# A change to a kernel

A Trainium2 kernel in Tile for eight cores. Each change is traced through the code before it is run; then its result is given, and at the end why.

## The inputs

From the reference program:

~~~python
D_MODEL = 2048
BATCH = 1
SEQ = 256
DEPTH = 2
CONV_CH = 512
CONV_K = 31
SC_CH = 512
SC_K = 3
N_HEADS = 12
HEAD_DIM = 64
ATT_W = N_HEADS * HEAD_DIM
DIL_GROUPS = ((128, 1), (512, 4), (2048, 16))
HEADS_PER_GROUP = N_HEADS // len(DIL_GROUPS)
ATT_OUT = HEADS_PER_GROUP * HEAD_DIM
Q_BLOCK = 64
N_BRANCH = 3
D_FF = -(-8 * D_MODEL // (3 * 256)) * 256
N_IN = 2 * CONV_CH + 3 * SC_CH + 3 * ATT_W + N_BRANCH * D_MODEL
NORM_EPS = 1e-6
LN_EPS = 1e-5
NEG = -1e30
kernel_name = "hybrid_gated_conformer_shortconv_dilated_alibi_encoder"
_drawn_inputs = setup_float32
def setup_float32(seed: int = 0) -> dict:
    key = jax.random.key(0)
    ks = jax.random.split(key, 20)
    def nrm(k, shape, fan_in):
        return jax.random.normal(k, shape, jnp.float32) * (fan_in ** -0.5)
    def gain(k, shape):
        return 1.0 + 0.02 * jax.random.normal(k, shape, jnp.float32)
    def small(k, shape):
        return 0.02 * jax.random.normal(k, shape, jnp.float32)
    return {
        "x": jax.random.normal(ks[0], (BATCH, SEQ, D_MODEL), jnp.float32),
        "norm1_g": gain(ks[1], (DEPTH, D_MODEL)),
        "w_in": nrm(ks[2], (DEPTH, D_MODEL, N_IN), D_MODEL),
        "b_gate": small(ks[3], (DEPTH, N_BRANCH * D_MODEL)),
        "conv_a_w": nrm(ks[4], (DEPTH, CONV_K, CONV_CH), CONV_K),
        "conv_a_b": small(ks[5], (DEPTH, CONV_CH)),
        "ln_a_g": gain(ks[6], (DEPTH, CONV_CH)),
        "ln_a_b": small(ks[7], (DEPTH, CONV_CH)),
        "w_a_out": nrm(ks[8], (DEPTH, CONV_CH, D_MODEL), CONV_CH),
        "conv_b_w": nrm(ks[9], (DEPTH, SC_K, SC_CH), SC_K),
        "w_b_out": nrm(ks[10], (DEPTH, SC_CH, D_MODEL), SC_CH),
        "w_c_out": nrm(ks[11], (DEPTH, ATT_OUT, D_MODEL), ATT_OUT),
        "w_o": nrm(ks[12], (DEPTH, D_MODEL, D_MODEL), D_MODEL),
        "norm2_g": gain(ks[13], (DEPTH, D_MODEL)),
        "w_ffn_gate": nrm(ks[14], (DEPTH, D_MODEL, D_FF), D_MODEL),
        "w_ffn_up": nrm(ks[15], (DEPTH, D_MODEL, D_FF), D_MODEL),
        "w_ffn_down": nrm(ks[16], (DEPTH, D_FF, D_MODEL), D_FF),
        "final_g": gain(ks[17], (D_MODEL,)),
    }
def setup_float32(seed=0):
    import zlib
    import numpy as np
    out = dict(_drawn_inputs(seed))
    spreads = {}
    factors = {'b_gate': 8.0,
     'conv_a_b': 3.246,
     'ln_a_g': 5.185,
     'ln_a_b': 6.511,
     'norm2_g': 3.019,
     'final_g': 2.826}
    for name, (base, spread) in spreads.items():
        noise = np.random.default_rng([zlib.crc32(name.encode()), seed]).standard_normal(out[name].shape)
        drawn = base * np.exp(spread * noise) if base else spread * noise
        out[name] = __import__('jax').numpy.asarray(drawn.astype(out[name].dtype))
    for name, factor in factors.items():
        out[name] = (out[name] * factor).astype(out[name].dtype)
    return out
def setup_inputs():
    return {k: jnp.asarray(v).astype(jnp.bfloat16) for k, v in setup_float32(0).items()}
~~~

## The kernel

This version passes the check below. Parts that the changes do not touch are left out, as marked.

~~~python
import numpy as np
import concourse.bass as bass
from concourse import mybir
BF = mybir.dt.bfloat16
F32 = mybir.dt.float32
AF = mybir.ActivationFunctionType
OP = mybir.AluOpType
AX = mybir.AxisListType
G8 = [list(range(8))]
D, S, DFF = 2048, 256, 5632
NH, HD = 12, 64
NEG = -1e30
INFLIGHT = 3
def input_shard_spec():
    return {}
def _tables():
    slopes = (2.0 ** (-8.0 * np.arange(1, NH + 1) / NH)).astype(np.float32)
    bias = np.full((8, 128, 512), NEG, np.float32)
    blk = np.zeros((8, 128, 2), np.float32)
    sel = np.zeros((8, 128, 256), np.float32)
    msk = np.zeros((8, 128, 1), np.float32)
    i = np.arange(128)
    for r in range(8):
# ... lines 24 to 33 left out
        blk[r, 64:, 1 - par] = 1.0
        top = 0 if par == 0 else 1
        sel[r, :, top * 128 : top * 128 + 64] = 1.0
        sel[r, :, (1 - top) * 128 + 64 : (1 - top) * 128 + 128] = 1.0
        msk[r, :64, 0] = 1.0 if par == 0 else 0.0
        msk[r, 64:, 0] = 0.0 if par == 0 else 1.0
    const = np.concatenate([blk, sel, msk, bias], axis=2)
    return const.astype(np.float32)
PACE = {0: {'EE1': 1, 'EE2': 2, 'st': 1, 'br1': 1, 'br2': 2, 'br0': 2, 'm0': 0, 'm1': 1, 'm2': 0, 'x': (1, 1, 1, 9), 'sx': 0,
            'f0': 2, 'f1': 2, 'f2': 1, 'f3': 1, 'f4': 0, 'f5': 3, 'd0': 2, 'd1': 2, 'sd': 0},
        1: {'EE1': 2, 'EE2': 2, 'st': 2, 'br1': 1, 'br2': 1, 'br0': 1, 'm0': 0, 'm1': 1, 'm2': 0, 'x': (1, 1, 1, 7), 'sx': 1,
            'f0': 3, 'f1': 2, 'f2': 1, 'f3': 0, 'f4': 0, 'f5': 0}}
def kernel(tc, ins, outs):
    nc = tc.nc
    out = outs[0]
    V, A, P, T = nc.vector, nc.scalar, nc.gpsimd, nc.tensor
    pid = nc.partition_id()
    par = pid % 2
    j = pid // 2
    q4 = pid // 4
    ctab = nc.inline_tensor(_tables(), name="ctab")
    itab = nc.inline_tensor(np.eye(128, dtype=np.float32), name="itab")
    import contextlib
    es = contextlib.ExitStack()
    cst = es.enter_context(tc.sbuf_pool(name="cst", bufs=1))
    wp = es.enter_context(tc.sbuf_pool(name="wp", bufs=1))
    sb = es.enter_context(tc.sbuf_pool(name="sb", bufs=1))
    rot = es.enter_context(tc.sbuf_pool(name="rot", bufs=2))
    ps = es.enter_context(tc.psum_pool(name="ps", bufs=1))
    es.enter_context(tc.manual_schedule(engines={mybir.EngineType.PE, mybir.EngineType.SP, mybir.EngineType.DVE, mybir.EngineType.Activation, mybir.EngineType.Pool}))
    def mmps(name="mm"):
        return ps.tile([128, 512], F32, name=name, tag="mm", bufs=5)
    def aux(name="aux", dt=F32, w=512):
        return ps.tile([128, w], dt, name=name, tag="aux", bufs=3)
    loads, smalls, LQ = [], [], []
    def wload(o, i, gate=None):
        ins_ = nc.sync.dma_start(out=o, in_=i)
        dep = mybir.DependencyInfo(mybir.DependencyClass.Sync, mybir.DependencyReason.DATA)
        if gate is not None:
            tc.add_manual_dep(ins_.ins, gate.ins.name, dep, reason="pace")
        if len(loads) >= INFLIGHT + 5:
            tc.add_manual_dep(ins_.ins, loads[-INFLIGHT].ins.name, dep, reason="pace")
        loads.append(ins_)
        for _ in range(min(3, len(smalls))):
            o_, i_ = smalls.pop(0)
            nc.sync.dma_start(out=o_, in_=i_)
    def pump(n, gate=None):
        for i in range(n):
            LQ.pop(0)(gate if i == 0 else None)
    def small(o, i):
        smalls.append((o, i))
    warm = cst.tile([128, 1], F32, name="warm")
    V.memset(warm[:], 0.0)
    identf = cst.tile([128, 128], F32, name="identf")
    A.dma_start(out=identf[:], in_=itab[:, :])
    prmA_ = cst.tile([34, 144], BF, name="prmA")
    prmA = prmA_[:, 0:128]
    A.dma_start(out=prmA[0:16, :], in_=ins["norm1_g"][0].rearrange("(k p) -> k p", p=128))
    A.activation(warm[:], warm[:], AF.Tanh)
    warmw = sb.tile([128, 256], BF, name="warmw", tag="fT0")
# ... lines 94 to 97 left out
    prmB_ = cst.tile([74, 144], BF, name="prmB")
    prmB = prmB_[:, 0:128]
    choff = par * 256 + j * 64
    def dup(row0, n, src):
        nc.sync.dma_start(prmB[row0 : row0 + n, :].rearrange("r (o c) -> r o c", o=2),
              src.rearrange("r (o c) -> r o c", o=1).to_broadcast([n, 2, 64]))
    ct = cst.tile([128, 259], F32, name="ct")
# ... lines 105 to 114 left out
    xt = [sb.tile([128, D], BF, name=f"xt{p_}", tag=f"mT{p_}") for p_ in range(2)]
    xv = ins["x"][0].rearrange("(t two) d -> two t d", two=2)
    xo_t = sb.tile([128, 2, 256], BF, name="xo_t", tag="xs")
    for p_ in range(2):
        A.dma_start(out=xo_t[:, p_, :], in_=xv[p_][:, bass.ds(pid * 256, 256)])
    fgb = cst.tile([128, 256], BF, name="fgb")
    small(fgb[:], ins["final_g"][bass.ds(pid * 256, 256)].rearrange("(o n) -> o n", o=1).to_broadcast([128, 256]))
    abias_t = cst.tile([128, 512], F32, name="abias_t")
    small(abias_t[:], ctab[bass.ds(pid, 1), :, 259:771].rearrange("o p f -> p (o f)"))
    abias = abias_t[:]
    def load_x(c0, c1):
        for p_ in range(2):
            wload(xt[p_][:, c0:c1], xv[p_][:, c0:c1])
    def wview(w):
        return w.rearrange("(r h p) n -> h p r n", h=2, p=128)
    u_off = [pid * 256 + q4 * 1536, 3584 + pid * 256 - q4 * 3072, 1024 + pid * 128 + q4 * 3072]
    u_w = [256, 256, 128]
    own = bass.ds(pid * 256, 256)
    WU = {}
    def load_u(l, u, s_, gate=None):
        t = wp.tile([128, 8, u_w[u]], BF, name=f"wu{u}{s_}", tag=f"wu{u}{s_}")
        kv = ins["w_in"][l].rearrange("(k p) n -> p k n", p=128)
        ksl = slice(8 * s_, 8 * s_ + 8) if l == 0 else slice(s_, 16, 2)
        wload(t[:], kv[:, ksl, bass.ds(u_off[u], u_w[u])], gate)
        WU[(u, s_)] = t
    WG, WB, WO, WF, WD = {}, {}, {}, {}, {}
    def queue(o_fn, i):
        LQ.append(lambda gate: wload(o_fn(), i, gate))
    def load_g(l, b):
        wi = wview(ins["w_in"][l])
        for h in range(2):
            def mk(h=h):
                WG[(b, h)] = wp.tile([128, 8, 256], BF, name=f"wg{b}{h}", tag=f"wg{b}{h}")
                return WG[(b, h)][:]
            queue(mk, wi[h][:, :, bass.ds(4864 + b * 2048 + pid * 256, 256)])
    def load_br(l, put):
        for nm, key in (("w_b_out", "b"), ("w_c_out", "c"), ("w_a_out", "a")):
            t = wp.tile([128, 4, 256], BF, name=f"w{key}", tag=f"w{key}")
            for R in range(8):
                row = 64 * (R // 2) + (256 * (R % 2) if key != "c" else 0)
                put(t[16 * R : 16 * R + 16, :, :], ins[nm][l][row : row + 64, own].rearrange("(c t) n -> c t n", t=4))
            WB[key] = t
    def load_o(l):
        wo = wview(ins["w_o"][l])
        for h in range(2):
            def mk(h=h):
                WO[h] = wp.tile([128, 8, 256], BF, name=f"wo{h}", tag=f"wo{h}")
                return WO[h][:]
            queue(mk, wo[h][:, :, own])
    def load_up(l):
        gv, uv = wview(ins["w_ffn_gate"][l]), wview(ins["w_ffn_up"][l])
        for h in range(2):
            def mk(h=h):
                WF[(0, h)] = wp.tile([128, 2, 8, 256], BF, name=f"wf{h}", tag=f"wf{h}")
                return WF[(0, h)][:, 0]
            queue(mk, gv[h][:, :, bass.ds(pid * 640, 256)])
            queue(lambda h=h: WF[(0, h)][:, 1], uv[h][:, :, bass.ds(pid * 640, 256)])
        for h in range(2):
            for r in (0, 4):
                def mk(h=h, r=r):
                    if r == 0:
                        WF[(1, h)] = wp.tile([128, 8, 896], BF, name=f"wr{h}", tag=f"wr{h}")
                    return WF[(1, h)][:, r : r + 4, 0:384]
                queue(mk, gv[h][:, r : r + 4, bass.ds(pid * 640 + 256, 384)])
                queue(lambda h=h, r=r: WF[(1, h)][:, r : r + 4, 512:896], uv[h][:, r : r + 4, bass.ds(pid * 640 + 256, 384)])
        for h in range(2):
            for c0, v in ((384, gv), (448, uv)):
                queue(lambda h=h, c0=c0: WF[(1, h)][:, :, c0 : c0 + 64], v[h][:, :, bass.ds(5120 + pid * 64, 64)])
    def load_d(l):
        dv = ins["w_ffn_down"][l][0:5120].rearrange("(r k) n -> k r n", r=8)
        for i in range(5):
            def mk(i=i):
                if i == 0:
                    t5 = wp.tile([128, 4, 256], BF, name="wd5", tag="wd5")
                    smalls.insert(0, (t5[:], ins["w_ffn_down"][l][5120:5632, own].rearrange("(p t) n -> p t n", t=4)))
                    WD[5] = t5
                WD[i] = wp.tile([128, 8, 256], BF, name=f"wd{i}", tag=("wg20", "wg21", "wg10", "wg11", "wg00")[i])
                return WD[i][:]
            queue(mk, dv[128 * i : 128 * i + 128][:, :, own])
    def load_w(l, order):
        for b in order:
            load_g(l, b)
        load_o(l)
        load_up(l)
        load_d(l)
    hold, smalls = smalls, []
    load_x(0, 1024)
    load_u(0, 0, 0)
    load_x(1024, 2048)
    load_u(0, 1, 0)
    dup(0, 62, ins["conv_a_w"].rearrange("l k c -> (l k) c")[:, bass.ds(choff, 64)])
    dup(62, 6, ins["conv_b_w"].rearrange("l k c -> (l k) c")[:, bass.ds(choff, 64)])
    for q_, nm in enumerate(("conv_a_b", "ln_a_g", "ln_a_b")):
        dup(68 + 2 * q_, 2, ins[nm][:, bass.ds(choff, 64)])
    nc.sync.dma_start(ct[:], ctab[bass.ds(pid, 1), :, 0:259].rearrange("o p f -> p (o f)"))
    load_u(0, 0, 1)
    smalls.extend(hold)
    load_u(0, 1, 1)
    load_u(0, 2, 0)
# ... lines 214 to 217 left out
    ident = cst.tile([128, 128], BF, name="ident")
    V.tensor_copy(ident[:], identf[:])
    onesf = cst.tile([128, 128], F32, name="onesf")
    V.memset(onesf[:], 1.0)
    mhalf = cst.tile([128, 2], F32, name="mhalf")
    V.memset(mhalf[:], -0.5)
    Apad = [cst.tile([128, 144], BF, name=f"Apad{i}") for i in range(2)]
    Bpad = [cst.tile([128, 144], BF, name=f"Bpad{i}") for i in range(2)]
    for t in Apad + Bpad:
        V.memset(t[:], 0.0)
    snd_o = cst.tile([64, 2, 128], BF, name="snd_o")
# ... lines 229 to 231 left out
    g10 = cst.tile([128, 16], F32, name="g10")
    V.tensor_copy(g10[:], pa0[:, 0:16])
    xT = [sb.tile([128, 8, 256], BF, name=f"xT{h}", tag=f"xTa{h}") for h in range(2)]
    def prep(kts):
        for kt in kts:
            tp = aux("tp", BF, 512)
            for p_ in range(2):
                T.transpose(tp[:, p_ * 128 : p_ * 128 + 128], xt[p_][:, kt * 128 : kt * 128 + 128], ident[:])
            if kt % 2:
                A.activation(xT[kt % 2][:, kt // 2, :], tp[:, 0:256], AF.Copy, scale=g10[:, kt : kt + 1])
            else:
                V.tensor_scalar(xT[kt % 2][:, kt // 2, :], tp[:, 0:256], g10[:, kt : kt + 1], None, OP.mult)
    xown = sb.tile([128, 2, 256], F32, name="xown")
    pA = cst.tile([128, 34], F32, name="pA")
    pB = cst.tile([128, 74], F32, name="pB")
    bgh = cst.tile([128, 12], F32, name="bgh")
    g2h = cst.tile([128, 4], F32, name="g2h")
    def params_b():
        pb = aux("pb", BF, 512)
        T.transpose(pb[:, 0:74], prmB, ident[0:74, 0:74])
        V.tensor_copy(pB[:], pb[:, 0:74])
    def params_a():
        pa = aux("pa", BF, 1024)
        T.transpose(pa[:, 512:546], prmA[0:34, :], ident[0:34, 0:34])
        for mt in range(2):
            for p_ in range(2):
                T.transpose(pa[:, mt * 256 + p_ * 128 : mt * 256 + p_ * 128 + 128], xo_t[:, p_, mt * 128 : mt * 128 + 128], ident[:])
        def copy_out():
            V.tensor_copy(pA[:], pa[:, 512:546])
            V.tensor_scalar(bgh[:], pA[:, 22:34], 0.5, None, OP.mult)
            V.tensor_scalar(g2h[:], pA[:, 18:22], 0.5, None, OP.mult)
            A.activation(xown[:].rearrange("p a b -> p (a b)"), pa[:, 0:512], AF.Copy)
        return copy_out
    def layer_params(l):
        Vp = rot.tile([128, 18], F32, name="Vp")
        V.memset(Vp[:], 0.0)
        W1 = pB[:, 31 * l : 31 * l + 31]
        V.tensor_copy(Vp[:, 1:17], W1[:, 0:31:2])
        cf = rot.tile([128, 36], F32, name="cf")
        dlt = rot.tile([128, 17], F32, name="dlt")
        V.tensor_scalar(cf[:, 0:15], W1[:, 1:31:2], 0.5, None, OP.mult)
        V.tensor_tensor(dlt[:], Vp[:, 1:18], Vp[:, 0:17], OP.subtract)
        V.scalar_tensor_tensor(cf[:, 15:32], dlt[:], mskp, Vp[:, 0:17], OP.mult, OP.add)
        V.tensor_scalar(cf[:, 15:32], cf[:, 15:32], 0.5, None, OP.mult)
        Wb = pB[:, 62 + 3 * l : 65 + 3 * l]
        V.tensor_copy(cf[:, 32:33], Wb[:, 1:2])
        vb = rot.tile([128, 4], F32, name="vb")
        V.memset(vb[:], 0.0)
        V.tensor_copy(vb[:, 1:3], Wb[:, 0:3:2])
        db = rot.tile([128, 3], F32, name="db")
        V.tensor_tensor(db[:], vb[:, 1:4], vb[:, 0:3], OP.subtract)
        V.scalar_tensor_tensor(cf[:, 33:36], db[:], mskp, vb[:, 0:3], OP.mult, OP.add)
        dg = cst.tile([128, 36, 128], BF, name=f"diag{l}", tag="diag", bufs=1)
        def diags(idx, eng=V):
            for i in idx:
                if eng is A:
                    A.activation(dg[:, i, :], ident[:], AF.Copy, scale=cf[:, i : i + 1])
                else:
                    V.tensor_scalar(dg[:, i, :], ident[:], cf[:, i : i + 1], None, OP.mult)
        lnh = cst.tile([128, 2], F32, name=f"lnh{l}")
        V.tensor_scalar(lnh[:, 0:1], pB[:, 70 + l : 71 + l], 0.5, None, OP.mult)
        V.tensor_scalar(lnh[:, 1:2], pB[:, 72 + l : 73 + l], 0.5, None, OP.mult)
        return dg, lnh, pB[:, 68 + l : 69 + l], diags
    def rstd_bcast(tot, nm):
        return rstd_mm(rstd_pow(tot, nm), nm)
    def rstd_pow(tot, nm):
        ms = rot.tile([128, 2], F32, name="ms" + nm)
        V.tensor_scalar(ms[:], tot, 1.0 / D, 1e-6, OP.mult, OP.add)
        rs = rot.tile([128, 2], F32, name="rs" + nm)
        P.tensor_tensor(rs[:], ms[:], mhalf[:], OP.pow)
        return rs
    def rstd_mm(rs, nm):
        dgm = rot.tile([128, 2, 128], F32, name="dgm")
        for p_ in range(2):
            V.tensor_scalar(dgm[:, p_, :], identf[:], rs[:, p_ : p_ + 1], None, OP.mult)
        bp = aux("bp")
        T.matmul(bp[:, 0:256], lhsT=onesf[:], rhs=dgm[:].rearrange("p a b -> p (a b)"), start=True, stop=True)
        rb = sb.tile([128, 256], F32, name="rb" + nm, tag="rb")
        V.tensor_copy(rb[:], bp[:, 0:256])
        rh = sb.tile([128, 256], F32, name="rh" + nm, tag="rh")
        A.activation(rh[:], bp[:, 0:256], AF.Copy, scale=0.5)
        return rb, rh
    class Exch:
        def __init__(self, stream, outs_, n):
            self.cm = tc.collective(replica_groups=G8, shared_outs=outs_, sems=n, stream=stream)
            self.cc = self.cm.__enter__()
            self.free = list(self.cc.sems)
        def send(self, dst, src, pat="R p f -> S p R f", **kw):
            sem = self.free.pop(0)
            inc = self.cc.remote_dma_broadcast_einops(dst, src, remote_sem=sem, repeat=pat, **kw)
            self.cc.wait_inc(sem, inc, acquire=[dst])
        def send2(self, dst, pieces):
            sem, inc = self.free.pop(0), 0
            for d, s_ in pieces:
                inc += self.cc.remote_dma_broadcast_einops(d, s_, remote_sem=sem, rearrange="R p S f -> S p R f")
            self.cc.wait_inc(sem, inc, acquire=[dst])
        def close(self):
            self.cm.__exit__(None, None, None)
    class SendX:
        def __init__(self, gcols, gscaled, c, psums, mms, pace, buf, ex=None):
            self.nm = "1" if buf == "a" else "2"
            self.sq = sb.tile([128, 2, 256], F32, name="sq", tag="sq")
            xg = sb.tile([128, 2, 256], F32, name="xg")
            xs = sb.tile([128, 2, 256], BF, name="xs", tag="xs")
# ... lines 336 to 338 left out
            def own_update(mt):
                V.scalar_tensor_tensor(xown[:, mt, :], psums[mt], c, xown[:, mt, :], OP.mult, OP.add)
                A.activation(self.sq[:, mt, :], xown[:, mt, :], AF.Square)
            self.ex, self.xT, self.sall = ex
            for n_, (mt, cs) in enumerate(pieces):
                mms(mt, cs)
                gt = V.scalar_tensor_tensor(xs[:, mt, cs], psums[mt][:, cs], gscaled[:, mt : mt + 1], xg[:, mt, cs], OP.mult, OP.add)
                self.ex.send(self.xT[mt][:, :, cs], xs[:, mt, cs])
                pace(n_, gt)
                if cs.stop == 256 and buf == "a":
                    own_update(mt)
# ... lines 350 to 352 left out
        def stats(self, l):
            sst = sb.tile([128, 2], F32, name="sst")
            sp_ = aux("sp")
            for p_ in range(2):
                for mt in range(2):
                    T.matmul(sp_[:, p_ : p_ + 1], lhsT=self.sq[:, mt, p_ * 128 : p_ * 128 + 128], rhs=onesf[:, 0:1], start=mt == 0, stop=mt == 1)
            gt = V.tensor_copy(sst[:], sp_[:, 0:2])
            self.ex.send(self.sall[:], sst[:])
            pump(PACE[0]["sd"] if self.nm == "1" else PACE[l]["sx"], gt)
        def bcast(self, nm):
            tot = rot.tile([128, 2], F32, name="tot")
            V.tensor_reduce(tot[:], self.sall[:].rearrange("p r f -> p f r"), AX.X, OP.add)
            return rstd_bcast(tot[:], nm)
    with tc.collective(replica_groups=G8, shared_outs=[], sems=58, stream="ring") as cc:
        cc.wait_entry_barrier(synchronizes=[mhalf[:]])
    sx = None
    for l in range(2):
        if l == 0:
            rz = [sb.tile([128, 8, 128], BF, name=f"rz{u}") for u in range(3)]
            sall0 = sb.tile([128, 8, 2], F32, name="sall0")
            zex = Exch("z", [t[:] for t in rz] + [sall0[:]], 4)
        zps = {}
        tiles = [(0, 0), (0, 1), (1, 0), (1, 1), (2, 0)]
        for ut in tiles:
            zps[ut] = mmps("zps")
        def zmm(ut, s_, idx=range(8)):
            u, t = ut
            for i in idx:
                kt = 8 * s_ + i if l == 0 else 2 * i + s_
                T.matmul(zps[ut][:, 0:256], lhsT=WU[(u, s_)][:, i, t * 128 : t * 128 + 128], rhs=xT[kt % 2][:, kt // 2, :],
                         start=(s_ == 0 and i == 0), stop=(s_ == 1 and i == 7))
        if l == 0:
            ss0 = sb.tile([128, 2], F32, name="ss0")
            for p_ in range(2):
                jk = rot.tile([128, 256], BF, name="jk", tag="b512", bufs=5)
                A.activation(jk[:], xo_t[:, p_, :], AF.Square, accum_out=ss0[:, p_ : p_ + 1])
            zex.send(sall0[:], ss0[:])
            prep(range(0, 8))
            zmm(tiles[0], 0)
            for i in range(8):
                prep([8 + i])
                zmm(tiles[1], 0, [i])
            ssq0 = rot.tile([128, 2], F32, name="ssq0")
            V.tensor_reduce(ssq0[:], sall0[:].rearrange("p r f -> p f r"), AX.X, OP.add)
            rs = rstd_pow(ssq0[:], "1")
            params_b()
            dg, lnh, cab, diags = layer_params(0)
            diags(range(8))
            diags(range(8, 12), A)
            diags(range(12, 16), A)
            diags(range(16, 22))
            diags(range(22, 26))
            for ut in tiles[2:4]:
                zmm(ut, 0)
            zmm(tiles[0], 1)
            zmm(tiles[1], 1)
            rb1, rh1 = rstd_mm(rs, "1")
            diags(range(26, 30))
            diags(range(30, 36), A)
            for ut in tiles[2:4]:
                zmm(ut, 1)
            pa_out = params_a()
            zmm(tiles[4], 0)
            zmm(tiles[4], 1)
        else:
            zmm(tiles[0], 0)
            sx.stats(l)
            for ut in tiles[1:]:
                zmm(ut, 0)
            zmm(tiles[0], 1)
            zmm(tiles[1], 1)
            rb1, rh1 = sx.bcast("1")
            for ut in tiles[2:]:
                zmm(ut, 1)
        def dyn(t, pr, idx):
            return t[pr, bass.ds(idx, 1), :].rearrange("p o f -> p (o f)")
        lo, hi, al = slice(0, 64), slice(64, 128), slice(0, 128)
        tgt = sb.tile([128, 6, 256], BF, name="tgt", tag="fT4")
        gps = {}
        def gate(b, mt, part=None, cs=slice(0, 256), gp=None):
            if part != 1:
                gps[(b, mt)] = gp or mmps("gp")
            gp = gps[(b, mt)]
            for h in range(2):
                if part is None or part == h:
                    for r in range(8):
                        T.matmul(gp[:, cs], lhsT=WG[(b, h)][:, r, mt * 128 : mt * 128 + 128], rhs=xT[h][:, r, cs],
                                 start=(h == 0 and r == 0), stop=(h == 1 and r == 7))
        def gate_out(b, mt, cs=slice(0, 256)):
            zh = rot.tile([128, 256], F32, name="zh", tag="f1k", bufs=4)
            V.tensor_tensor(zh[:, cs], gps[(b, mt)][:, cs], rh1[:, cs], OP.mult)
            A.activation(tgt[:, mt * 3 + b, cs], zh[:, cs], AF.Tanh, bias=bgh[:, 6 * l + 2 * b + mt : 6 * l + 2 * b + mt + 1])
        for u in range(3):
            EE = sb.tile([64, 2, 4, 256], BF, name=f"EE{u}", tag=f"mT{u % 2}")
            E1, E2 = EE[:, 0], EE[:, 1]
            for t in range(2 if u < 2 else 1):
                for b2 in range(2):
                    pr = slice(64 * b2, 64 * b2 + 64)
                    V.tensor_tensor(E1[:, 2 * t + b2, :], zps[(u, t)][pr, 0:256], rb1[pr, :], OP.mult)
            if u == 2:
                A.activation(E1[:, 2:4, :], E1[:, 0:2, :], AF.Copy)
            for p_ in range(2):
                src = E1[:, :, 128 - 128 * p_ : 256 - 128 * p_]
                if p_:
                    gt = V.tensor_copy(E2[:, :, 128:256], src)
                else:
                    A.activation(E2[:, :, 0:128], src, AF.Copy)
            zex.send2(rz[u][:], [(rz[u][0:64], E1.rearrange("p j (q f) -> p (j q) f", q=2)), (rz[u][64:128], E2.rearrange("p j (q f) -> p (j q) f", q=2))])
            if u == 0 and l == 0:
                pa_out()
            if u:
                pump(PACE[l][f"EE{u}"], gt)
            if u == 1:
                tg = rot.tile([128, 128], BF, name="tg")
                A.activation(tg[:], dyn(rz[0], al, 2 + par), AF.Tanh, scale=0.5)
                V.scalar_tensor_tensor(Apad[0][:, 8:136], tg[:], 1.0, dyn(rz[0], al, par), OP.add, OP.mult)
                V.tensor_copy(Apad[1][lo, 8:136], Apad[0][hi, 8:136])
                V.tensor_copy(Apad[1][hi, 8:136], Apad[0][lo, 8:136])
                kx = rot.tile([64, 128], BF, name="kx")
                V.tensor_copy(kx[:], rz[0][hi, 7, :])
        zex.close()
        stall = sb.tile([128, 8, 4], F32, name="stall")
        rx = [sb.tile([128, 4, 256], BF, name=f"rx{i}", tag=f"fT{i+1}") for i in range(3)]
        mT = [sb.tile([128, 8, 256], BF, name=f"mT{h}", tag=f"mT{h}") for h in range(2)]
        xTb = [sb.tile([128, 8, 256], BF, name=f"xT{h}", tag=f"xTb{h}") for h in range(2)]
        sallb = sb.tile([128, 8, 2], F32, name="sallb")
        mex = Exch("m", [stall[:]] + [t[:] for t in rx + mT + xTb] + [sallb[:]], 13)
        def conv_a():
            cps = aux("cps")
            for i in range(32):
                src, s = (Apad[0], i - 7) if i < 15 else (Apad[1], i - 15 - 8)
                T.matmul(cps[:, 0:128], lhsT=dg[:, i, :], rhs=src[:, 8 + s : 136 + s], start=i == 0, stop=i == 31)
            return cps
        gate(1, 0)
        cps = conv_a()
        gate_out(1, 0)
        scp = aux("scp")
        T.matmul(scp[:, 0:128], lhsT=rz[0][lo, 4, :], rhs=rz[0][lo, 7, :], start=True, stop=True)
        T.matmul(scp[:, 128:256], lhsT=rz[0][lo, 4, :], rhs=kx[:], start=True, stop=True)
        T.matmul(scp[:, 256:384], lhsT=rz[0][lo, 5, :], rhs=rz[1][lo, 0, :], start=True, stop=True)
        T.matmul(scp[:, 384:512], lhsT=rz[0][lo, 6, :], rhs=rz[1][lo, 1, :], start=True, stop=True)
        C = rot.tile([128, 128], F32, name="C", tag="f512", bufs=5)
        A.activation(C[:], cps[:, 0:128], AF.Identity, bias=cab)
        C2 = rot.tile([128, 128], F32, name="C2", tag="f512", bufs=5)
        V.tensor_tensor(C2[:], C[:], C[:], OP.mult)
        V.tensor_tensor(Bpad[0][:, 8:136], dyn(rz[1], al, 4 + par), dyn(rz[1], al, 6 + par), OP.mult)
        V.tensor_copy(Bpad[1][lo, 8:136], Bpad[0][hi, 8:136])
        V.tensor_copy(Bpad[1][hi, 8:136], Bpad[0][lo, 8:136])
        ss = rot.tile([128, 512], F32, name="ss", tag="f2k", bufs=2)
        V.scalar_tensor_tensor(ss[:], scp[:], 0.125, abias, OP.mult, OP.add)
        nmx = rot.tile([128, 1], F32, name="nmx")
        V.tensor_reduce(nmx[:], ss[:], AX.X, OP.max, negate=True)
        pp = rot.tile([128, 512], BF, name="pp", tag="b1k", bufs=3)
        sm = rot.tile([128, 1], F32, name="sm")
# ... lines 507 to 511 left out
        st = sb.tile([128, 4], F32, name="st")
        gt = V.tensor_copy(st[:], stp[:, 0:4])
        pump(PACE[l]["st"], gt)
        mex.send(stall[:], st[:])
        ri = rot.tile([128, 1], F32, name="ri")
        V.reciprocal(ri[:], sm[:])
        pn = rot.tile([128, 512], BF, name="pn", tag="b1k", bufs=3)
        V.tensor_scalar(pn[:], pp[:], ri[:], None, OP.mult)
        gate(1, 1, 1)
        bps = aux("bps")
        T.matmul(bps[:, 0:128], lhsT=dg[:, 32, :], rhs=Bpad[0][:, 8:136], start=True, stop=False)
        for i in range(3):
            T.matmul(bps[:, 0:128], lhsT=dg[:, 33 + i, :], rhs=Bpad[1][:, 7 + i : 135 + i], start=False, stop=i == 2)
        v2 = rot.tile([64, 128], BF, name="v2")
        V.tensor_copy(v2[:], dyn(rz[2], lo, 4 + q4))
        snd_b = sb.tile([64, 2, 128], BF, name="snd_b")
        V.tensor_tensor(snd_b[:, bass.ds(par, 1), :].rearrange("p o f -> p (o f)"), bps[lo, 0:128], dyn(rz[2], lo, 2 * par + q4), OP.mult)
        gt = V.tensor_tensor(snd_b[:, bass.ds(1 - par, 1), :].rearrange("p o f -> p (o f)"), bps[hi, 0:128], dyn(rz[2], hi, 2 * par + q4), OP.mult)
        def send_br(i, s_, gt):
            pump(PACE[l][f"br{i}"], gt)
            mex.send(rx[i][:], s_[:].rearrange("p a b -> p (a b)"), "R (c t) f -> S (R c) t f", sizes={"c": 16})
        send_br(1, snd_b, gt)
        gate_out(1, 1)
        gate(2, 0, 0)
        vps = aux("vps", BF, 512)
        T.transpose(vps[:, 0:128], rz[1][:, 2, :], ident[:])
        T.transpose(vps[:, 128:192], rz[1][lo, 3, :], ident[lo, 0:64])
        T.transpose(vps[:, 192:256], v2[:], ident[lo, 0:64])
        vv = rot.tile([128, 4, 64], BF, name="vv")
# ... lines 541 to 544 left out
        pt = rot.tile([128, 512], BF, name="pt", tag="b1k", bufs=3)
# ... lines 546 to 548 left out
        tot4 = rot.tile([128, 4], F32, name="tot4")
        V.tensor_reduce(tot4[:], stall[:].rearrange("p r f -> p f r"), AX.X, OP.add)
        vals = rot.tile([128, 4], F32, name="vals")
        V.tensor_scalar(vals[:, 0:4:2], tot4[:, 0:2], 1.0 / 512, None, OP.mult)
        m2 = rot.tile([128, 2], F32, name="m2")
        V.tensor_tensor(m2[:], vals[:, 0:4:2], vals[:, 0:4:2], OP.mult)
        va = rot.tile([128, 2], F32, name="va")
# ... lines 556 to 563 left out
        dl = rot.tile([128, 4, 128], F32, name="dl", tag="f2k", bufs=2)
# ... lines 565 to 574 left out
        uu = rot.tile([128, 128], F32, name="uu", tag="f512", bufs=5)
        V.tensor_tensor(uu[:], C[:], bcp[:, 0:128], OP.subtract)
        V.tensor_tensor(uu[:], uu[:], bcp[:, 128:256], OP.mult)
        hh = rot.tile([128, 128], F32, name="hh", tag="f512", bufs=5)
        V.tensor_scalar(hh[:], uu[:], lnh[:, 0:1], lnh[:, 1:2], OP.mult, OP.add)
        th = rot.tile([128, 128], F32, name="th", tag="f512", bufs=5)
        A.activation(th[:], hh[:], AF.Tanh)
        snd_a = sb.tile([64, 2, 128], BF, name="snd_a")
# ... lines 583 to 590 left out
        for mt in range(2):
            mm = []
            for i, key in ((1, "b"), (2, "c")):
# ... lines 594 to 596 left out
                m_ = rot.tile([128, 256], F32, name=f"m{i}", tag="f1k", bufs=4)
# ... lines 598 to 601 left out
        for mt in range(2):
            for n_, cs in enumerate(halves):
# ... lines 604 to 608 left out
                for t in range(4):
                    T.matmul(ya[:, 0:128], lhsT=WB["a"][:, t, mt * 128 : mt * 128 + 128], rhs=rx[0][:, t, cs], start=t == 0, stop=t == 3)
                m_ = rot.tile([128, 128], F32, name="ma", tag="f512", bufs=5)
                V.scalar_tensor_tensor(m_[:], tgt[:, mt * 3, cs], 1.0, ya[:, 0:128], OP.add, OP.mult)
                msd = rot.tile([128, 128], BF, name="msd", tag="b512", bufs=5)
                gt = V.tensor_tensor(msd[:], m_[:], mbc[mt][:, cs], OP.add)
                mex.send(mT[mt][:, :, cs], msd[:])
                if mt or n_:
                    pump(PACE[l][f"m{mt + mt * n_}"], gt)
        wps = [mmps("wps")[:, 0:256] for mt in range(2)]
        def womm(mt, h, cs):
            for r in range(8):
                T.matmul(wps[mt][:, cs], lhsT=WO[h][:, r, mt * 128 : mt * 128 + 128], rhs=mT[h][:, r, cs],
                         start=(h == 0 and r == 0), stop=(h == 1 and r == 7))
        def wo_piece(mt, cs):
            if mt == 0:
                womm(0, 0, cs)
                womm(1, 0, cs)
            womm(mt, 1, cs)
        def pace_x(n_, gt):
            pump(PACE[l]["x"][n_], gt)
        sx = SendX(pA[:, 18 + 2 * l : 20 + 2 * l], g2h[:, 2 * l : 2 * l + 2], 0.5, wps, wo_piece, pace_x, "b", (mex, xTb, sallb))
        xT = sx.xT
        acts = []
        def act_loads(n):
            for _ in range(min(n, len(acts))):
                o_, i_ = acts.pop(0)
                A.dma_start(out=o_, in_=i_)
        if l == 0:
            load_br(1, lambda o_, i_: acts.append((o_, i_)))
            for s_ in range(2):
                for u in range(3):
                    LQ.append(lambda gate, u=u, s_=s_: load_u(1, u, s_, gate))
        fT = [sb.tile([128, 8, 256], BF, name=f"fT{i}", tag=f"fT{i}") for i in range(5)] + [sb.tile([128, 4, 256], BF, name="fT5")]
        with_stats = sx
        def mmcol(pt_, i, up, h, cs=slice(0, 256)):
            for r in range(8):
                if i < 2:
                    w = WF[(0, h)][:, up, r, 128 * i : 128 * i + 128]
                else:
                    c0 = 128 * (i - 2) + (512 if up else 0)
                    w = WF[(1, h)][:, r, c0 : c0 + 128]
                T.matmul(pt_[:, cs], lhsT=w, rhs=xT[h][:, r, cs], start=(h == 0 and r == 0), stop=(h == 1 and r == 7))
        first = [mmps("fp") for _ in range(4)]
        fl = [(0, 0), (0, 1), (1, 0), (1, 1)]
        ft_ = list(zip(first, fl))
        for p_, (i, up) in ft_:
            mmcol(p_, i, up, 0, halves[0])
        sx.stats(l)
        mex.close()
        for p_, (i, up) in ft_:
            mmcol(p_, i, up, 1, halves[0])
        for p_, (i, up) in ft_:
            mmcol(p_, i, up, 0, halves[1])
        for p_, (i, up) in ft_[:3]:
            mmcol(p_, i, up, 1, halves[1])
        rb2, rh2 = sx.bcast("2")
        with tc.collective(replica_groups=G8, shared_outs=[t[:] for t in fT], sems=6, stream="f") as cc:
            def finish(i, gp, up):
                n = 128 if i < 5 else 64
                usrc = up[:, 0:256] if i < 5 else gp[64:128, 0:256]
                rbu = rb2[:] if i < 5 else rb2[64:128]
                gh = rot.tile([128, 256], F32, name="gh", tag="f1k", bufs=4)
                V.tensor_tensor(gh[0:n], gp[0:n, 0:256], rh2[0:n], OP.mult)
                t_ = rot.tile([128, 256], BF, name="ft", tag="b512", bufs=5)
                A.activation(t_[0:n], gh[0:n], AF.Tanh)
                us = rot.tile([128, 256], BF, name="us", tag="b512", bufs=5)
                V.tensor_tensor(us[0:n], usrc, rbu, OP.mult)
                a_ = rot.tile([128, 256], BF, name="fa", tag="b512", bufs=5)
                V.scalar_tensor_tensor(a_[0:n], t_[0:n], 1.0, gh[0:n], OP.add, OP.mult)
                fs = sb.tile([128, 256], BF, name="fs", tag="fs", bufs=3)
                gt = V.tensor_tensor(fs[0:n], a_[0:n], us[0:n], OP.mult)
                pump(PACE[l][f"f{i}"], gt)
                if i < 5:
                    inc = cc.remote_dma_broadcast_einops(fT[i][:], fs[:], remote_sem=cc.sems[i], repeat="R p f -> S p R f")
                else:
                    inc = cc.remote_dma_broadcast_einops(fT[i][:], fs[0:64], remote_sem=cc.sems[i], repeat="R (c t) f -> S (R c) t f", sizes={"c": 16})
                cc.wait_inc(cc.sems[i], inc, acquire=[fT[i][:]])
                act_loads(3)
            finish(0, first[0], first[1])
            if l == 0:
                dg, lnh, cab, diags = layer_params(1)
            for p_, (i, up) in ft_[3:]:
                mmcol(p_, i, up, 1, halves[1])
            finish(1, first[2], first[3])
            for i in range(2, 5):
                gp, up = mmps("fp"), mmps("fp")
                for p_, u_ in ((gp, 0), (up, 1)):
                    for h in range(2):
                        mmcol(p_, i, u_, h)
                finish(i, gp, up)
                if l == 0:
                    diags(range(12 * (i - 2), 12 * (i - 2) + 8))
                    diags(range(12 * (i - 2) + 8, 12 * (i - 2) + 12), A)
            gp = mmps("fp")
            for h in range(2):
                mmcol(gp, 5, 0, h)
            finish(5, gp, None)
        ks = [(i, r) for i in range(5) for r in range(8)] + [(5, t) for t in range(4)]
        if l == 0:
            dps = [mmps("dps")[:, 0:256] for _ in range(2)]
            def dmm(mt, cs):
                for n_, (i, r) in enumerate(ks):
                    T.matmul(dps[mt], lhsT=WD[i][:, r, mt * 128 : mt * 128 + 128], rhs=fT[i][:, r, :], start=n_ == 0, stop=n_ == 43)
            def pace_d(mt, gt):
                if mt:
                    load_w(1, (1, 2, 0))
                    pump(PACE[0]["d1"], gt)
                else:
                    pump(PACE[0]["d0"], gt)
            rz = [sb.tile([128, 8, 128], BF, name=f"rz{u}") for u in range(3)]
            xTa = [sb.tile([128, 8, 256], BF, name=f"xT{h}", tag=f"xTa{h}") for h in range(2)]
            salla = sb.tile([128, 8, 2], F32, name="salla")
            zex = Exch("z", [t[:] for t in rz + xTa] + [salla[:]], 6)
            act_loads(6)
            sx = SendX(pA[:, 16:18], pA[:, 16:18], 1.0, dps, dmm, pace_d, "a", (zex, xTa, salla))
            xT = sx.xT
    xtok = sb.tile([128, 2, 256], F32, name="xtok", tag="sq")
    for p_ in range(2):
        tp = aux("tpf")
        for mt in range(2):
            T.transpose(tp[:, mt * 128 : mt * 128 + 128], xown[:, mt, p_ * 128 : p_ * 128 + 128], identf[:])
        A.activation(xtok[:, p_, :], tp[:, 0:256], AF.Copy)
    fin = [sb.tile([128, 8, 256], BF, name=f"fin{p_}", tag=f"xTa{p_}") for p_ in range(2)]
    fst = [sb.tile([128, 2, 8], F32, name=f"fst{p_}") for p_ in range(2)]
    ov = out[0].rearrange("(t two) d -> two t d", two=2)
    fex = Exch("x", [fin[0][:], fin[1][:], fst[0][:], fst[1][:]], 8)
    def finish_rows(p_):
        tt_ = rot.tile([128, 1], F32, name="tt_")
        V.tensor_reduce(tt_[:], fst[p_][:].rearrange("p a b -> p (a b)"), AX.X, OP.add)
        V.tensor_scalar(tt_[:], tt_[:], 1.0 / D, 1e-6, OP.mult, OP.add)
        rr = rot.tile([128, 1], F32, name="rr")
        P.tensor_tensor(rr[:], tt_[:], mhalf[:, 0:1], OP.pow)
        ob = sb.tile([128, 8, 256], BF, name=f"ob{p_}", tag=f"mT{p_}")
        for hs in halves if p_ else [slice(0, 256)]:
            V.tensor_scalar(ob[:, :, hs], fin[p_][:, :, hs], rr[:], None, OP.mult)
        nc.sync.dma_start(out=ov[p_], in_=ob[:].rearrange("p r f -> p (r f)"))
    for p_ in range(2):
        for c_, cs in enumerate(halves):
            dp = mmps("dpf")
            for n_, (i, r) in enumerate(ks):
                T.matmul(dp[:, 0:128], lhsT=fT[i][:, r, p_ * 128 : p_ * 128 + 128], rhs=WD[i][:, r, cs], start=n_ == 0, stop=n_ == 43)
            if p_ and c_ == 0:
                finish_rows(0)
            xf = rot.tile([128, 128], F32, name="xf", tag="f512", bufs=5)
            V.tensor_tensor(xf[:], dp[:, 0:128], xtok[:, p_, cs], OP.add)
            s1 = rot.tile([128, 1], F32, name="s1")
            jk = rot.tile([128, 128], BF, name="jk", tag="b512", bufs=5)
            A.activation(jk[:], xf[:], AF.Square, accum_out=s1[:])
            fex.send(fst[p_][:, c_, :], s1[:], "R p f -> S p (R f)")
            fx = rot.tile([128, 128], BF, name="fx", tag="b512", bufs=5)
# ... lines 760 to 766 left out
~~~

## The check

Each version is built for the chip and then run in the instruction-level simulator with its race detector on. The run must end, and the outputs must be finite and agree with the reference within bounds. A version can fail by a data race, a semaphore race, a deadlock, NaN or inf, wrong values, a read of memory that it has not written, or a refusal by the build. The simulator fills memory that was never written with NaN and refuses most reads of bytes that still belong to an earlier tile. Tile gives a tile its slot at its first write; tiles of one tag take their slots in the order in which the code first writes them, while other ready work may be reordered; a deadlock over slots is found when the kernel is built. The race detector takes semaphore waits and drains, with what follows from them, as order. Queue order serves between TensorE's matmuls and transposes, except in the row-tile case below; on another engine it does not order a compute instruction's write after an earlier compute instruction's read, whatever the distance. It also counts as data races, when nothing orders them, two engines on one PSUM bank and 32-partition quadrant, reads included; two matmuls from different row tiles of one tiling mode into one bank and quadrant; and two Pool instructions in which different Q7 cores both read or both write the same 16 partitions, the cores being counted from each operand's start partition. A wait on an engine's compute instruction covers its earlier compute instructions. Most reads of SBUF or PSUM bytes last written under another tensor's name are refused, padding included.

## Change 1, to the kernel above

~~~diff
--- before.py
+++ after.py
@@ -39,10 +39,10 @@
         msk[r, 64:, 0] = 0.0 if par == 0 else 1.0
     const = np.concatenate([blk, sel, msk, bias], axis=2)
     return const.astype(np.float32)
-PACE = {0: {'EE1': 1, 'EE2': 2, 'st': 1, 'br1': 1, 'br2': 2, 'br0': 2, 'm0': 0, 'm1': 1, 'm2': 0, 'x': (1, 1, 1, 9), 'sx': 0,
-            'f0': 2, 'f1': 2, 'f2': 1, 'f3': 1, 'f4': 0, 'f5': 3, 'd0': 2, 'd1': 2, 'sd': 0},
-        1: {'EE1': 2, 'EE2': 2, 'st': 2, 'br1': 1, 'br2': 1, 'br0': 1, 'm0': 0, 'm1': 1, 'm2': 0, 'x': (1, 1, 1, 7), 'sx': 1,
-            'f0': 3, 'f1': 2, 'f2': 1, 'f3': 0, 'f4': 0, 'f5': 0}}
+PACE = {0: {'EE1': 1, 'EE2': 2, 'st': 1, 'br1': 1, 'br2': 2, 'br0': 2, 'm0': 0, 'm1': 1, 'm2': 0, 'x': (1, 1, 1, 5), 'sx': 0,
+            'f0': 2, 'f1': 2, 'f2': 1, 'f3': 0, 'f4': 0, 'f5': 3, 'd0': 1, 'd1': 3, 'sd': 1},
+        1: {'EE1': 2, 'EE2': 2, 'st': 2, 'br1': 1, 'br2': 1, 'br0': 1, 'm0': 0, 'm1': 1, 'm2': 0, 'x': (1, 1, 1, 5), 'sx': 0,
+            'f0': 5, 'f1': 0, 'f2': 0, 'f3': 0, 'f4': 0, 'f5': 0}}
 def kernel(tc, ins, outs):
     nc = tc.nc
     out = outs[0]
@@ -167,30 +167,28 @@
             def mk(h=h):
                 WF[(0, h)] = wp.tile([128, 2, 8, 256], BF, name=f"wf{h}", tag=f"wf{h}")
                 return WF[(0, h)][:, 0]
-            queue(mk, gv[h][:, :, bass.ds(pid * 640, 256)])
-            queue(lambda h=h: WF[(0, h)][:, 1], uv[h][:, :, bass.ds(pid * 640, 256)])
+            queue(mk, gv[h][:, :, bass.ds(pid * 704, 256)])
+            queue(lambda h=h: WF[(0, h)][:, 1], uv[h][:, :, bass.ds(pid * 704, 256)])
         for h in range(2):
             for r in (0, 4):
                 def mk(h=h, r=r):
                     if r == 0:
                         WF[(1, h)] = wp.tile([128, 8, 896], BF, name=f"wr{h}", tag=f"wr{h}")
-                    return WF[(1, h)][:, r : r + 4, 0:384]
-                queue(mk, gv[h][:, r : r + 4, bass.ds(pid * 640 + 256, 384)])
-                queue(lambda h=h, r=r: WF[(1, h)][:, r : r + 4, 512:896], uv[h][:, r : r + 4, bass.ds(pid * 640 + 256, 384)])
-        for h in range(2):
-            for c0, v in ((384, gv), (448, uv)):
-                queue(lambda h=h, c0=c0: WF[(1, h)][:, :, c0 : c0 + 64], v[h][:, :, bass.ds(5120 + pid * 64, 64)])
+                    return WF[(1, h)][:, r : r + 4, 0:448]
+                queue(mk, gv[h][:, r : r + 4, bass.ds(pid * 704 + 256, 448)])
+                queue(lambda h=h, r=r: WF[(1, h)][:, r : r + 4, 448:896], uv[h][:, r : r + 4, bass.ds(pid * 704 + 256, 448)])
     def load_d(l):
-        dv = ins["w_ffn_down"][l][0:5120].rearrange("(r k) n -> k r n", r=8)
+        dv = ins["w_ffn_down"][l].rearrange("(r k) n -> k r n", r=8)
         for i in range(5):
             def mk(i=i):
-                if i == 0:
-                    t5 = wp.tile([128, 4, 256], BF, name="wd5", tag="wd5")
-                    smalls.insert(0, (t5[:], ins["w_ffn_down"][l][5120:5632, own].rearrange("(p t) n -> p t n", t=4)))
-                    WD[5] = t5
                 WD[i] = wp.tile([128, 8, 256], BF, name=f"wd{i}", tag=("wg20", "wg21", "wg10", "wg11", "wg00")[i])
                 return WD[i][:]
             queue(mk, dv[128 * i : 128 * i + 128][:, :, own])
+    def load_d5(l):
+        t5 = wp.tile([128, 4, 256], BF, name="wd5", tag="wd5")
+        for R in range(8):
+            A.dma_start(out=t5[16 * R : 16 * R + 16, :, :], in_=ins["w_ffn_down"][l][704 * R + 640 : 704 * R + 704, own].rearrange("(c t) n -> c t n", t=4))
+        WD[5] = t5
     def load_w(l, order):
         for b in order:
             load_g(l, b)
@@ -300,10 +298,14 @@
         rs = rot.tile([128, 2], F32, name="rs" + nm)
         P.tensor_tensor(rs[:], ms[:], mhalf[:], OP.pow)
         return rs
-    def rstd_mm(rs, nm):
+    def rstd_diag(rs):
         dgm = rot.tile([128, 2, 128], F32, name="dgm")
         for p_ in range(2):
             V.tensor_scalar(dgm[:, p_, :], identf[:], rs[:, p_ : p_ + 1], None, OP.mult)
+        return dgm
+    def rstd_mm(rs, nm):
+        dgm = rs if nm == "1d" else rstd_diag(rs)
+        nm = nm[0]
         bp = aux("bp")
         T.matmul(bp[:, 0:256], lhsT=onesf[:], rhs=dgm[:].rearrange("p a b -> p (a b)"), start=True, stop=True)
         rb = sb.tile([128, 256], F32, name="rb" + nm, tag="rb")
@@ -370,7 +372,8 @@
         if l == 0:
             rz = [sb.tile([128, 8, 128], BF, name=f"rz{u}") for u in range(3)]
             sall0 = sb.tile([128, 8, 2], F32, name="sall0")
-            zex = Exch("z", [t[:] for t in rz] + [sall0[:]], 4)
+            stall = sb.tile([128, 8, 4], F32, name="stall")
+            zex = Exch("z", [t[:] for t in rz] + [sall0[:], stall[:]], 5)
         zps = {}
         tiles = [(0, 0), (0, 1), (1, 0), (1, 1), (2, 0)]
         for ut in tiles:
@@ -383,30 +386,30 @@
                          start=(s_ == 0 and i == 0), stop=(s_ == 1 and i == 7))
         if l == 0:
             ss0 = sb.tile([128, 2], F32, name="ss0")
+            prep(range(0, 8))
             for p_ in range(2):
                 jk = rot.tile([128, 256], BF, name="jk", tag="b512", bufs=5)
                 A.activation(jk[:], xo_t[:, p_, :], AF.Square, accum_out=ss0[:, p_ : p_ + 1])
             zex.send(sall0[:], ss0[:])
-            prep(range(0, 8))
             zmm(tiles[0], 0)
             for i in range(8):
                 prep([8 + i])
                 zmm(tiles[1], 0, [i])
+            params_b()
+            dg, lnh, cab, diags = layer_params(0)
+            diags(range(0, 4))
+            diags(range(4, 16), A)
             ssq0 = rot.tile([128, 2], F32, name="ssq0")
             V.tensor_reduce(ssq0[:], sall0[:].rearrange("p r f -> p f r"), AX.X, OP.add)
             rs = rstd_pow(ssq0[:], "1")
-            params_b()
-            dg, lnh, cab, diags = layer_params(0)
-            diags(range(8))
-            diags(range(8, 12), A)
-            diags(range(12, 16), A)
-            diags(range(16, 22))
-            diags(range(22, 26))
+            diags(range(16, 20))
+            dgm0 = rstd_diag(rs)
+            diags(range(20, 26))
             for ut in tiles[2:4]:
                 zmm(ut, 0)
             zmm(tiles[0], 1)
             zmm(tiles[1], 1)
-            rb1, rh1 = rstd_mm(rs, "1")
+            rb1, rh1 = rstd_mm(dgm0, "1d")
             diags(range(26, 30))
             diags(range(30, 36), A)
             for ut in tiles[2:4]:
@@ -470,13 +473,6 @@
                 V.tensor_copy(Apad[1][hi, 8:136], Apad[0][lo, 8:136])
                 kx = rot.tile([64, 128], BF, name="kx")
                 V.tensor_copy(kx[:], rz[0][hi, 7, :])
-        zex.close()
-        stall = sb.tile([128, 8, 4], F32, name="stall")
-        rx = [sb.tile([128, 4, 256], BF, name=f"rx{i}", tag=f"fT{i+1}") for i in range(3)]
-        mT = [sb.tile([128, 8, 256], BF, name=f"mT{h}", tag=f"mT{h}") for h in range(2)]
-        xTb = [sb.tile([128, 8, 256], BF, name=f"xT{h}", tag=f"xTb{h}") for h in range(2)]
-        sallb = sb.tile([128, 8, 2], F32, name="sallb")
-        mex = Exch("m", [stall[:]] + [t[:] for t in rx + mT + xTb] + [sallb[:]], 13)
         def conv_a():
             cps = aux("cps")
             for i in range(32):
@@ -512,7 +508,13 @@
         st = sb.tile([128, 4], F32, name="st")
         gt = V.tensor_copy(st[:], stp[:, 0:4])
         pump(PACE[l]["st"], gt)
-        mex.send(stall[:], st[:])
+        zex.send(stall[:], st[:])
+        zex.close()
+        rx = [sb.tile([128, 4, 256], BF, name=f"rx{i}", tag=f"fT{i+1}") for i in range(3)]
+        mT = [sb.tile([128, 8, 256], BF, name=f"mT{h}", tag=f"mT{h}") for h in range(2)]
+        xTb = [sb.tile([128, 8, 256], BF, name=f"xT{h}", tag=f"xTb{h}") for h in range(2)]
+        sallb = sb.tile([128, 8, 2], F32, name="sallb")
+        mex = Exch("m", [t[:] for t in rx + mT + xTb] + [sallb[:]], 12)
         ri = rot.tile([128, 1], F32, name="ri")
         V.reciprocal(ri[:], sm[:])
         pn = rot.tile([128, 512], BF, name="pn", tag="b1k", bufs=3)
@@ -629,6 +631,7 @@
             pump(PACE[l]["x"][n_], gt)
         sx = SendX(pA[:, 18 + 2 * l : 20 + 2 * l], g2h[:, 2 * l : 2 * l + 2], 0.5, wps, wo_piece, pace_x, "b", (mex, xTb, sallb))
         xT = sx.xT
+        load_d5(l)
         acts = []
         def act_loads(n):
             for _ in range(min(n, len(acts))):
@@ -645,9 +648,11 @@
             for r in range(8):
                 if i < 2:
                     w = WF[(0, h)][:, up, r, 128 * i : 128 * i + 128]
+                elif i < 5:
+                    c0 = 128 * (i - 2) + (448 if up else 0)
+                    w = WF[(1, h)][:, r, c0 : c0 + 128]
                 else:
-                    c0 = 128 * (i - 2) + (512 if up else 0)
-                    w = WF[(1, h)][:, r, c0 : c0 + 128]
+                    w = WF[(1, h)][:, r, :].rearrange("p (g c) -> p g c", g=2)[:, :, 384:448]
                 T.matmul(pt_[:, cs], lhsT=w, rhs=xT[h][:, r, cs], start=(h == 0 and r == 0), stop=(h == 1 and r == 7))
         first = [mmps("fp") for _ in range(4)]
         fl = [(0, 0), (0, 1), (1, 0), (1, 1)]
@@ -684,7 +689,6 @@
                 else:
                     inc = cc.remote_dma_broadcast_einops(fT[i][:], fs[0:64], remote_sem=cc.sems[i], repeat="R (c t) f -> S (R c) t f", sizes={"c": 16})
                 cc.wait_inc(cc.sems[i], inc, acquire=[fT[i][:]])
-                act_loads(3)
             finish(0, first[0], first[1])
             if l == 0:
                 dg, lnh, cab, diags = layer_params(1)
@@ -707,9 +711,15 @@
         ks = [(i, r) for i in range(5) for r in range(8)] + [(5, t) for t in range(4)]
         if l == 0:
             dps = [mmps("dps")[:, 0:256] for _ in range(2)]
+            def dpart(mt, n0, n1):
+                for n_ in range(n0, n1):
+                    i, r = ks[n_]
+                    T.matmul(dps[mt], lhsT=WD[i][:, r, mt * 128 : mt * 128 + 128], rhs=fT[i][:, r, :], start=n_ == 0, stop=n_ == 43)
             def dmm(mt, cs):
-                for n_, (i, r) in enumerate(ks):
-                    T.matmul(dps[mt], lhsT=WD[i][:, r, mt * 128 : mt * 128 + 128], rhs=fT[i][:, r, :], start=n_ == 0, stop=n_ == 43)
+                if mt == 0:
+                    dpart(0, 0, 16)
+                    dpart(1, 0, 16)
+                dpart(mt, 16, 44)
             def pace_d(mt, gt):
                 if mt:
                     load_w(1, (1, 2, 0))
@@ -719,10 +729,12 @@
             rz = [sb.tile([128, 8, 128], BF, name=f"rz{u}") for u in range(3)]
             xTa = [sb.tile([128, 8, 256], BF, name=f"xT{h}", tag=f"xTa{h}") for h in range(2)]
             salla = sb.tile([128, 8, 2], F32, name="salla")
-            zex = Exch("z", [t[:] for t in rz + xTa] + [salla[:]], 6)
-            act_loads(6)
+            stall = sb.tile([128, 8, 4], F32, name="stall")
+            zex = Exch("z", [t[:] for t in rz + xTa] + [salla[:], stall[:]], 7)
             sx = SendX(pA[:, 16:18], pA[:, 16:18], 1.0, dps, dmm, pace_d, "a", (zex, xTa, salla))
             xT = sx.xT
+            act_loads(10)
+            smalls.extend(acts)
     xtok = sb.tile([128, 2, 256], F32, name="xtok", tag="sq")
     for p_ in range(2):
         tp = aux("tpf")
~~~

### Trace

1. Hunks in order.
- PACE: new pump counts against `LQ`.
- `load_up`: per-core stride 704; `wr{h}` holds gate in 0:448 and up in 448:896; four tail loads removed.
- `load_d`: whole `w_ffn_down`, 704 rows per r; `wd5` moves to `load_d5`, eight DMAs on A.
- `rstd_diag` split from `rstd_mm`; tag `dgm`, bufs 2.
- Layer-0 `zex`: `stall` added, 5 semaphores.
- `prep`, Square, `diags` and `rstd_pow` reordered; `dgm0` made earlier.
- `zex.close()` and the `mex` set-up move below the `st` send; `mex` has 12 semaphores.
- `load_d5(l)` called after the "b" `SendX`.
- `mmcol`: up offset 448; `i == 5` uses a rearranged `lhsT`.
- `act_loads(3)` removed from `finish`.
- `dmm` split by `dpart` over two `mm` tiles.
- Second `zex`: `stall`, 7 semaphores; `act_loads(10)` and `smalls.extend(acts)` after the "a" `SendX`.

2. Does `LQ` run dry, or is a tile used before its load is traced? Entries per layer: gates 6, `wo` 2, `load_up` 4+8 = 12, `wd` 5, total 25 (29 before). Lines 214 to 217, `_tables` and parts of `__init__` are left out, so the start is calibrated on the passing counts.
- Old layer 0: EE1..br0 10, m 1, x 12, f 9, total 32, d0 2, total 34 of 29+6. One entry remains at `load_w(1)`.
- New layer 0: 10+1+8+8 = 27, d0 1, total 28 of 31. At `pace_d(1)`, d1 3 pops the last three `load_u`, all before the first layer-1 `zmm`. Then sd 1 pops `WG(1,0)`.
- Old layer 1: d1 2 takes the remaining entry plus one; 9+1+10+1+6 = 27 more gives 28 of 29. New: 1+9+1+8+0+5 = 24 of 25. Both tables fall one short, which points to one unprinted pop per layer (k = 1), since all five `WD` are needed.
- With k = 1, new layer 0 after x: 20 popped, exactly 6+2+12, so every `WF` load precedes `mmcol`. f0..f2 pop the five `WD`; f5 pops three `load_u`, d0 one, and d1 two plus `WG(1,0)`. Layer 1 pops 1+1+9+1+8+5 = 25, or 24 plus k if k falls once outside. In the old table with k in layer 0, 35 of 35 are gone at d0, and 2+27 = 29 closes layer 1 with no second pop. So k is a single pop in layer 0. The new layer 1 count is then 1+1+24−1 = 25 of 25, and the queue closes exactly.
- Layer 1 through x: 2+9+1+8 = 20, so the `WF` loads are complete and f0 5 pops the `WD`. Gate timing: both tables have two entries popped before EE1 and identical EE..m counts, so from EE1 on the gate loads are traced as before.

3. Slot reuse by `WD` and `WU`: `wd*` take the `wg` tags after the gates are read. `load_u(1,..)` reuses the `wu` slots, whose layer-0 readers finished long before. `WG(1,0)` (tag `wg10`) at d1 displaces `WD[2]`. Its readers are `dpart(·,16,44)`; `pace` is called after `mms(1)`, so those reads are already traced. sd pops `wg11` (`WD[3]`), also after `dmm`. No cycle arises.

4. Index agreement. Core r owns FFN columns 704r..704r+703, and 8·704 = 5632. For i<2 the columns are 704r+128i. For i = 2..4 they are 704r+256+128(i−2), with gate at c0 0, 128, 256 and up at 448, 576, 704..832. `dv[128i:128i+128][:, r]` is row 704r+128i+k, which matches. Tail: gate 384:448 and up 448+384 = 832:896 both map to 704r+640..703. With `g=2`, c = 448, and `[:, :, 384:448]` gives gate on output partitions 0:64 and up on 64:128, as `finish(5)` reads them. `fT5` partition 16R+c, slot t holds sender R's row 4c+t. `t5[16R+c, t]` is row 704R+640+4c+t, so the two agree. The last row read is 5631.

5. Is the new `lhsT` legal? Its shape is [128, 2, 64] with steps 448 and 1 inside one partition row, maximum element 895 of the 896. The Trainium skill's "SBUF — State Buffer" states that later dims are element steps along the partition, and these stay inside the tensor. The output has 128 partitions, M = 2·64. `rearrange` splits a contiguous 896 run, which is a valid view. Whether the builder accepts a stationary operand with two free dims the Trainium skill does not say, so this stays an open build risk and not a shown fault.

6. `load_d5` on A with tag `wd5`, bufs 1. In layer 1 the DMAs wait for the layer-0 `dpart` reads, which were traced earlier, at the end of layer 0, so A is not blocked in a cycle. The eight DMAs write disjoint partition ranges, all before the first `WD[5]` read.

7. Late `wb`, `wc`, `wa` loads. `acts` holds 24 entries; `act_loads(10)` issues ten on A and 14 go to `smalls`, drained three per `wload`. The first layer-1 wloads are sd 1, EE1 2, EE2 2: 15 ≥ 14, so all are drained by EE2. The order is b, c, a, and the `WB` readers come after `st` and `br*`. Every byte is written in trace order before it is read. In layer 1 `acts` is empty and the block is skipped.

8. Exchange semaphores. First `zex`: `sall0`, three `send2`, `stall`, which is 5 of 5. Second: the old count 6 plus `stall` is 7. `mex`: 13−1 = 12. Does `stall` get overwritten too early? The second `stall` shares the tag; layer 0's reader `tot4` precedes that allocation, and it is a `shared_outs` entry of the new `zex`, acquired by `wait_inc` before `tot4`. `rx` (tags `fT1..3`) and `mT` are now created later; their first sends, `send_br(1)` onward, follow the new `Exch("m")`. `EE` readers on the `mT` tags come before it. The `z` collective now spans `gate(1,0)` and the conv, and none of that work depends on `mex`.

9. PSUM groups in `dmm`. `dps[0]` and `dps[1]` are separate `mm` tiles and therefore separate banks. The Trainium skill's "PSUM — Partial Sum Buffer" says `first_mm` clears only the bank holding the output, so interleaving is safe. For mt 0: n 0..15, then 16..43. For mt 1: 0..15 in the first call and 16..43 in the second. Each group has one start and one stop. `dps[1]` is read only after `mms(1)`.

10. Layer-0 reorder. `diags` covers 0–3, 4–15, 16–19, 20–25, 26–29, 30–35, which is all 36. `dgm0` is read by the `bp` matmul before any other `dgm` tile exists. `nm[0]` turns "1d" into "1". The A Squares now follow the `prep` copies and touch only SBUF. V's `ssq0` reduce waits on peers' sends, which need only A's Squares, and those do not wait on later V work. `aux` allocation order is unchanged.

11. Space: `wr` and `wd5` keep their shapes and `stall` keeps its tag, so there is no growth.

12. Forecast. Queue counts, indices, semaphore counts and PSUM groups all close. The riskiest new access is the two-free-dim `lhsT` at `i == 5`; its data is closed by the `0:448` and `448:896` loads, while its acceptance by the build remains the main doubt. Second is the longer `z` collective carrying `stall`, closed by `wait_inc(..., acquire=[dst])`. The version is expected to pass.

Verdict before the run: it passes the check (chance of passing: 62 in 100).

### Result

The version was refused by the build.

~~~text
AssertionError: matmul: the stationary operand (lhsT) lowers to [[7168, 128], [448, 2], [1, 64]], which must be a [K, M] pattern with exactly one free dimension (got 3 dims including the partition dim); slice or rearrange lhsT so its free dims merge (the compiler back end: "RHS AP can only have one free dimension")
~~~

## Trying a fix

The message gives the stationary operand as [[7168, 128], [448, 2], [1, 64]] and asks for one free dimension. That is the `i == 5` view in `mmcol`: 7168 = 8·896 is the row of `wr{h}`, 448 the distance from gate to up, and 384:448 the 64 tail columns. Step 5 left this shape as a build risk. The change moved the up tail from 448:512 to 832:896, so the runs no longer merge. A repair must give each matmul one run. Splitting the up load would restore adjacency but add queue entries and upset `PACE`. Two 64-column chains, gate and up, keep the loads and counts; a second PSUM tile puts both on partitions 0:64. Every other printed `lhsT` view has one free dimension or merges to one.

~~~diff
--- before.py
+++ after.py
@@ -649,10 +649,8 @@
                 if i < 2:
                     w = WF[(0, h)][:, up, r, 128 * i : 128 * i + 128]
-                elif i < 5:
+                else:
                     c0 = 128 * (i - 2) + (448 if up else 0)
-                    w = WF[(1, h)][:, r, c0 : c0 + 128]
-                else:
-                    w = WF[(1, h)][:, r, :].rearrange("p (g c) -> p g c", g=2)[:, :, 384:448]
-                T.matmul(pt_[:, cs], lhsT=w, rhs=xT[h][:, r, cs], start=(h == 0 and r == 0), stop=(h == 1 and r == 7))
+                    w = WF[(1, h)][:, r, c0 : c0 + (128 if i < 5 else 64)]
+                T.matmul(pt_[0 : 128 if i < 5 else 64, cs], lhsT=w, rhs=xT[h][:, r, cs], start=(h == 0 and r == 0), stop=(h == 1 and r == 7))
         first = [mmps("fp") for _ in range(4)]
         fl = [(0, 0), (0, 1), (1, 0), (1, 1)]
@@ -672,6 +670,6 @@
             def finish(i, gp, up):
                 n = 128 if i < 5 else 64
-                usrc = up[:, 0:256] if i < 5 else gp[64:128, 0:256]
-                rbu = rb2[:] if i < 5 else rb2[64:128]
+                usrc = up[0:n, 0:256]
+                rbu = rb2[0:n]
                 gh = rot.tile([128, 256], F32, name="gh", tag="f1k", bufs=4)
                 V.tensor_tensor(gh[0:n], gp[0:n, 0:256], rh2[0:n], OP.mult)
@@ -705,8 +703,9 @@
                     diags(range(12 * (i - 2), 12 * (i - 2) + 8))
                     diags(range(12 * (i - 2) + 8, 12 * (i - 2) + 12), A)
-            gp = mmps("fp")
-            for h in range(2):
-                mmcol(gp, 5, 0, h)
-            finish(5, gp, None)
+            gp, up = mmps("fp"), mmps("fp")
+            for p_, u_ in ((gp, 0), (up, 1)):
+                for h in range(2):
+                    mmcol(p_, 5, u_, h)
+            finish(5, gp, up)
         ks = [(i, r) for i in range(5) for r in range(8)] + [(5, t) for t in range(4)]
         if l == 0:
~~~

For `i == 5`, `c0` is 384 for gate and 832 for up, each a plain run of 64 inside 896. Both outputs fill partitions 0:64, which `finish` reads. The added `mm` tile takes one of five slots, and each earlier holder is read by a `finish` or its epilogue already traced, so no slot cycle is expected. Queue and semaphore counts stay. The remaining risk is a fault elsewhere in this large change that the build refusal hid. Chance of passing: 77 in 100.

The patched version passed the check.

The run confirms that contiguous 64-column views pass the build, and that the extra `mm` tile brings no slot deadlock or race; the patched version was not run on a chip. The patch cures the fault for the check and keeps the new loads, counts and exchanges. It gives up the packed tail: `i == 5` takes 32 matmuls of 64 columns per layer where 16 of 128 stood, and a second PSUM tile.

## Why change 1 failed

The rule that decides the case comes from the build's message: a matmul's stationary operand has exactly one free dimension besides its partitions. Before the change the four tail loads put the gate tail and the up tail side by side at 384:448 and 448:512, so `c0 : c0 + 128` at `i == 5` was one contiguous run.

On a chip. The build refuses this version, so no program exists and nothing reaches a chip.

The trace in hindsight. Step 5 wrote out the deciding steps, 448 and 1, then called the operand "an open build risk and not a shown fault", and step 12 forecast a pass over that open question. It leaned on the Trainium skill's "SBUF — State Buffer", which tells how later dims address memory; that a view stays inside its row does not make it a legal stationary operand. The code gave a warning: every printed `lhsT` of the passing kernel has one contiguous free run, and the removed loads over `((384, gv), (448, uv))` were what made the `i == 5` slice one.

Step 2 miscounts. EE1..br0 in layer 0 is 1+2+1+1+2+2 = 9, not 10, so the printed pops before d1 are 33 of 35 in the old table and 27 of 31 in the new. Its "1+1+24−1" is also muddled: the plain sum for layer 1 is d1's spare pop, sd 1, then 9+1+8+0+5 = 23, which gives 25.

Over both layers the printed pops are 62 for 64 entries in the old table and 54 for 56 in the new, so emptying the queue takes two unprinted pops, not the single one that step 2 infers. With both in layer 0 the new total before d1 is 29 of 31, and d1 has its spare pop. One per layer closes the queue as well, and the printed lines do not decide between the two. The patched version leaves these counts alone and passes.

To carry over. When a change re-lays a weight tile so that a matmul's `lhsT` becomes a sliced `rearrange`, write out its [step, count] pairs. If the free dims do not merge into one (an inner run of 64 under a step of 448 does not), expect the build to refuse it.
